# A change to a kernel

A Trainium2 kernel in raw Bass. Each change is traced through the code before it is run; then its result is given, and at the end why.

## The inputs

From the reference program:

~~~python
D_MODEL = 1024
BATCH = 1
SEQ = 512
DEPTH = 2
GRID_W = 64
CTX_LEN = 256
Q_BLOCK = 128
EPS = 1e-6
ROPE_BASE = 10000.0
H_A = 8
Q_LORA = 384
KV_LORA = 256
NOPE_A = 64
ROPE_A = 32
V_A = 64
H_B = 4
DH_B = 64
V_B = 2 * DH_B
D_FF = 2816
CONV_W = 3
QKV_B = H_B * 2 * DH_B
IN_W = Q_LORA + KV_LORA + ROPE_A + 3 * QKV_B + 2 * D_MODEL
A_HEADS = 8
HEAD_DIM = 64
A_WIDTH = A_HEADS * HEAD_DIM
IDX_HEADS = 4
IDX_DIM = 64
TOPK_MAX = 256
ATTN_SCALE = HEAD_DIM ** -0.5
IDX_SCALE = (IDX_DIM ** -0.5) * (IDX_HEADS ** -0.5)
ROPE_THETA = 500000.0
ROT_DIM = HEAD_DIM // 4
B_HEADS = 4
B_DK = 32
B_DV = 64
B_KWIDTH = B_HEADS * B_DK
B_VWIDTH = B_HEADS * B_DV
GATE_RANK = 16
GATE_TAU = 16.0
CHUNK = 64
POOL_WINDOWS = (2, 4, 8, 16)
C_GROUPS = 4
C_GROUP_DIM = 64
C_WIDTH = C_GROUPS * C_GROUP_DIM
MIX_WIDTH = A_WIDTH + B_VWIDTH + C_WIDTH
IN_WIDTH = sum(SPLIT_SIZES)
CONV_WIDTH = 3
_drawn_inputs = setup_inputs
def setup_inputs(seed=0):
    out = dict(first_inputs(seed))
    for name, value in second_inputs(seed + 1).items():
        if name != "x":
            out[name + "_2"] = value
    return out
def setup_inputs(seed=0):
    import zlib
    import numpy as np
    out = dict(_drawn_inputs(seed))
    spreads = {}
    factors = {'g_mix': 5.568,
     'g_ffn': 3.047,
     'g_q': 8.0,
     'g_kv': 8.0,
     'lam_q1': 4.593,
     'lam_k1': 4.801,
     'lam_q2': 4.577,
     'lam_k2': 5.167,
     'g_sub': 4.843,
     'conv_b': 4.653,
     'b_gate_2': 8.0,
     'gla_norm_g_2': 5.886,
     'norm2_g_2': 2.749,
     'conv_b_2': 6.677,
     'final_norm_g_2': 2.842}
    for name, (base, spread) in spreads.items():
        noise = np.random.default_rng([zlib.crc32(name.encode()), seed]).standard_normal(out[name].shape)
        drawn = base * np.exp(spread * noise) if base else spread * noise
        out[name] = __import__('jax').numpy.asarray(drawn.astype(out[name].dtype))
    for name, factor in factors.items():
        out[name] = (out[name] * factor).astype(out[name].dtype)
    return out
~~~

## The kernel

This version passes the check below. Parts that the changes do not touch are left out, as marked.

~~~python
import math
import numpy as np
import concourse.bass as bass
import concourse.mybir as mybir
from concourse.alu_op_type import AluOpType as ALU
P = 128
D = 1024
DC = D // P
CTX, SEQ = 256, 512
TOK = CTX + SEQ
LAYERS = 2
EPS = 1e-6
# ... lines 13 to 21 left out
HEADS, HD = 8, 64
IDX_HEADS = 4
TOPK = min(256, SEQ // 4)
IDX_SCALE = (HD ** -0.5) * (IDX_HEADS ** -0.5)
ROPE_THETA, ROT = 500000.0, 16
GLA_HEADS, DK, DV = 4, 32, 64
# ... lines 28 to 31 left out
QT = SEQ // P
# ... lines 33 to 92 left out
    return sum(len(range(slot, len(tiles), slots)) for tiles, slots in zip(ADA_GROUPS[1:group], ADA_SLOTS[1:])
               if slot < slots)
class Count:
    def __init__(self, n=0):
        self.n, self.i, self.per = n, None, 0
    def add(self, k=1):
        self.n += k
        return self
    def now(self, back=0, times=1):
        v = (self.n - back) * times
        return v if self.i is None else self.i * (self.per * times) + v
# ... lines 104 to 123 left out
LAT = [(CTX, SEQ)]
def roped(tiles):
    events, pending = [], None
    for name, groups, rope in tiles:
        events += [("gemm", name, g) for g in groups]
        if pending is not None:
            events.append(("rot", pending, None))
        pending = name if rope else None
    if pending is not None:
# ... lines 133 to 148 left out
    after = {("qr", 0): ("dq", 3), ("qr", 1): ("qr", 0), ("qn", 0): ("qr", 1)}
# ... lines 150 to 185 left out
            at += 1
        slots[at].append(piece)
        done += w
    return [slots[2 * i:2 * i + 2] for i in range(len(steps))]
def key_fills(l):
    units = []
    for m in range(H_B):
        units += tile_of(("dk", m), BOTH)
        if m:
            units.insert(len(units) - 1, ("rot", ("dk", m - 1), None))
    return laid_out(units + [("rot", ("dk", H_B - 1), None)], l, True)
def gate_fills(l):
    return laid_out([e for m in range(DC) for e in tile_of(("ga", m), groups_of(l))], l, False)
def closes_slab(name, g):
    kind, m = name
    if kind in ("qr", "qn"):
        return g == LAT[0] and Q_TILES.index(name) % 2 == 1
    return g == LAT[0] and (kind != "kn" or m == H_A // 2 - 1)
def indexed(t):
    return [("idx", (t, h), None) for h in range(IDX_HEADS)]
def plain(*names):
    return [("gemm", name, g) for name in names for g in LAT]
GATE_ROW, KEY_ROW = 32, 64
IN2_INDEX = (plain(("qi", 0), ("qi", 1), "kgw") + [("rot", ("qi", 0), None), ("rot", ("qi", 1), None)]
             + plain(("uc", 0)) + [("rot", "ki", None), ("turn", "wi", None)])
IN2_PLAIN = (plain(("uc", 1)) + indexed(1) + plain("qb") + indexed(2) + plain("kb") + indexed(3)
             + plain(("rb", 0), ("rb", 1)) + [("gate", "z", None)])
# ... lines 213 to 219 stand in the diff
IN2_AT = [LAYERS * (MIX_SLABS + OUT_SLABS) + BOTH_SLABS + FFN_SLABS + l * (IN2_SLABS + OUT_SLABS + FFN_SLABS)
          for l in range(LAYERS)]
POOL_SLABS = [range(n + 5, n + 20) for n in IN2_AT]
OUT2_AT = [n + IN2_SLABS for n in IN2_AT]
FFN2_AT = [n + OUT_SLABS for n in OUT2_AT]
DOWN1_AT = IN2_AT[0] - 3 * DC
OUT1_AT = [MIX_SLABS, 2 * MIX_SLABS + OUT_SLABS + BOTH_SLABS]
DOWN2_AT = [n + 2 * FC for n in FFN2_AT]
SPARE = {2: 114, OUT1_AT[0] + OUT_SLABS + 1: 84, MIX_SLABS + OUT_SLABS + BOTH_SLABS + 1: 116, OUT1_AT[1] + OUT_SLABS + 1: 104,
         OUT2_AT[0] + 2: 24, OUT2_AT[1] + 2: 24}
def place_of(n):
    return (n - sum(e < n for e in SPARE)) % SPLIT_SLOTS
def slab_before(n):
    return max(k for k in range(n - SPLIT_SLOTS - 1, n) if k not in SPARE and place_of(k) == place_of(n))
def passes_over(n, passed):
    if n - SPLIT_SLOTS - 1 in SPARE and n not in passed:
        passed.add(n)
        return True
    return False
def build(nc, wstream, ada_w, c_in, params, x_in, rope_tab, pos_in, cnt_in, ada_first, c_cols, out):
    from contextlib import ExitStack
    ctx = ExitStack()
    with ctx:
        top = [16512]
        def sb(name, shape, dt=F32, at=None):
            n = 4 * int(np.prod(shape[1:]))
            n = -(-n // 32) * 32
            if at is None:
# ... lines 248 to 347 left out
        va = ph("va", 48, [P, QT, 512])
# ... lines 349 to 381 left out
        mix = ph("mix", 0, [P, DC, SEQ])
# ... lines 383 to 385 left out
        pT2 = [ph(f"pT2{i}", 114 + 4 * i, [P, 2, SEQ]) for i in range(2)]
        top8 = ph("top8", 108, [P, 8])
        mix_hl = [ph(f"mix_hl{k}", a, [P, 2, SEQ], F32R) for k, a in enumerate((78, 82, 122, 126, 56, 66, 62, 74))]
        ps = ctx.enter_context(nc.psum_tensor("ps", [P, 8, BANK], F32))
# ... lines 390 to 404 left out
        def sem(name):
            return ctx.enter_context(nc.semaphore(name))
# ... lines 407 to 419 left out
        rows_ready = sem("rows_ready")
        mods_ready = sem("mods_ready")
        mod_ready = sem("mod_ready")
        v_lam = sem("v_lam")
        acc_taken = sem("acc_taken")
        sq_ready = sem("sq_ready")
        sq_summed = sem("sq_summed")
        sums_ready = sem("sums_ready")
        var_ready = sem("var_ready")
        root_ready = sem("root_ready")
        rstd_ready = sem("rstd_ready")
        rstd_spread = sem("rstd_spread")
        full_ready = sem("full_ready")
        hi_ready = sem("hi_ready")
        hl_ready = sem("hl_ready")
        v_step = sem("v_step")
        a_step = sem("a_step")
        x_loaded = sem("x_loaded")
        x_first = sem("x_first")
        rot_done = sem("rot_done")
        rope_in = sem("rope_in")
        far_ready = sem("far_ready")
        conv_done = sem("conv_done")
        silu_done = sem("silu_done")
        merge_done = sem("merge_done")
        gate_ready = sem("gate_ready")
        s_ready = sem("s_ready")
        s_max = sem("s_max")
        p_ready = sem("p_ready")
        p_normed = sem("p_normed")
        t_ready = sem("t_ready")
        t_taken = sem("t_taken")
        o_ready = sem("o_ready")
        o_taken = sem("o_taken")
        gate_ln = sem("gate_ln")
        lev_d = sem("lev_d")
        lev_e = sem("lev_e")
        qk_ready = sem("qk_ready")
        att_ready = sem("att_ready")
        att_off = sem("att_off")
        att_masked = sem("att_masked")
        ang_ready = sem("ang_ready")
        trig_ready = sem("trig_ready")
        idx_ready = sem("idx_ready")
        relu_ready = sem("relu_ready")
        score_step = sem("score_step")
        pool_ready = sem("pool_ready")
        g_step = sem("g_step")
        stored = sem("stored")
        final_ready = sem("final_ready")
        part_ready = sem("part_ready")
        raised_spread = sem("raised_spread")
        rs_ready = sem("rs_ready")
        tab_made = sem("tab_made")
        gl_scaled = sem("gl_scaled")
        qk_scaled = sem("qk_scaled")
        rb_scaled = sem("rb_scaled")
        search_on = sem("search_on")
        pooled = {}
        block = ctx.enter_context(nc.Block())
# ... lines 480 to 560 left out
        def _(pe):
            slab, res, sq, hl = Count(), Count(), Count(), Count()
            items, outs, norms, added = Count(), Count(), Count(), Count()
# ... lines 564 to 568 left out
            def open_acc(n, bank=None):
                res.add()
                if bank is not None:
# ... lines 572 to 575 left out
                if res.n > ACC_BANKS or res.i is not None:
# ... lines 577 to 595 left out
            def norm(segs, sums, heads=1):
                tiles = norm_sums(segs, sums, heads)
                norm_spread(0, tiles, heads)
            def norm_sums(segs, sums, heads=1):
# ... lines 600 to 602 left out
                weight = col("ones") if heads == 1 else col("headsum", 0, P)[:, 0:P:DV]
                tiles = [[c0 + t * P for c0, n in groups for t in range(n // P)] for _, groups in segs]
                count, at = sum(map(len, tiles)), 0
                for j, ((K, _), columns) in enumerate(zip(segs, tiles)):
# ... lines 607 to 612 left out
                    for c in columns:
                        o = ps[:, NORM_BANK, at * heads:(at + 1) * heads]
# ... lines 615 to 618 left out
            def norm_spread(first, count, heads=1, signal=rstd_spread):
                pe.wait_ge(rstd_ready, norms.now())
                for t in range(count):
                    j = first + t
                    for h in range(heads):
                        n = P // heads
                        mm = nc.tensor.matmul(ps[h * n:(h + 1) * n, ACC_BANKS + t // QT, (t % QT) * P:(t % QT + 1) * P],
                                              rstd[:, j * heads + h:j * heads + h + 1].to_broadcast([P, n]),
                                              col("ident", 0, P), start=True, stop=True)
                mm.then_inc(signal, 1)
            def wait_hl(n):
                hl.add(n)
                pe.wait_ge(hl_ready, hl.now())
# ... lines 632 to 642 left out
                pe.wait_ge(c_ready, 1)
                pe.wait_ge(block_loaded[b], 16)
                for k in range(DC):
                    r = slice(C_ROWS * (k % 4), C_ROWS * (k % 4) + C_ROWS)
                    mm = nc.tensor.matmul(ps[r, FIRST_BANKS[b], :], ada_c[0][:, k, :], first_w[b][:, k, :], start=k < 4,
                                          stop=k >= 4, tile_position=(0, r.start))
                mm.then_inc(block_summed, 1)
            def pick(b):
                picked.add()
                pe.wait_ge(rows_ready, picked.now())
                for q in range(FIRST_COLS // P):
                    mm = nc.tensor.matmul(ps[:, FIRST_BANKS[b], 2 * q:2 * q + 2], first_rows[b][:, q * P:(q + 1) * P],
                                          col("pick", 0, 2), start=True, stop=True)
                mm.then_inc(mods_ready, 1)
            picked = Count()
            def first_two(groups, act, beside=()):
                ws = [open_slab() for _ in groups]
                accs = [[open_acc(g[1]) for g in gs] for gs in groups]
                for k in range(DC):
                    if 1 <= k <= len(beside):
                        beside[k - 1]()
                    wait_hl(1)
                    for w, os, gs in zip(ws, accs, groups):
                        for o, g in zip(os, gs):
                            mm = product(o, w, k, act(k, g), k == 0, k == DC - 1)
                            if k == DC - 1:
                                mm.then_inc(slab_used if g == gs[-1] else acc_ready, 1)
# ... lines 670 to 675 stand in the diff
                        if s == 0:
# ... lines 677 to 684 stand in the diff
                            wait_hl(1)
                        for o, g in zip(accs[s], groups):
                            mm = product(o, ws[s], order[n], act(order[n], g), False, n == DC - 1)
                            if n == DC - 1:
                                mm.then_inc(slab_used if g == groups[-1] else part_ready, 1)
            def project(events, weight, act, perm, src, fresh=False, norm_step=None, layer=None, at=None,
                        beside=()):
                at, w = dict(at or {}), None
                if fresh:
                    names = [events[0][1], next(n for _, n, _ in events if n != events[0][1])]
                    first = [[g for kind, n, g in events if kind == "gemm" and n == name] for name in names]
                    before = res.n
                    first_two(first, act(names[0]), beside)
                    at = {names[0]: before + len(first[0]), names[1]: res.n}
                    events = events[sum(map(len, first)):]
                for kind, name, g in events:
                    if kind == "gemm":
                        t0, K, opens, closes, last = weight(name)
                        if opens and (name not in at):
                            w = open_slab()
                        gemm(w, t0, K, act(name), g, closes and g == last)
                        at[name] = res.n
                    elif kind == "idx":
                        index_logits(*name)
                    elif kind == "norm":
                        norm_step(name)
                    elif kind == "turn":
# ... lines 712 to 718 left out
                    elif kind == "gate":
# ... lines 720 to 730 left out
            placed = {}
            def mla(l):
                beside = ()
                if l == 0:
# ... lines 735 to 738 left out
                    norm_spread(0, tiles)
# ... lines 740 to 746 left out
                def step(what):
                    if what == "sums":
                        placed["tiles"] = norm_sums([(3, own_tokens(l, G)), (2, BOTH)], sumL[l])
                    elif what == "spread":
                        norm_spread(0, placed["tiles"])
# ... lines 752 to 755 left out
                def weight(name):
                    kind, m = name
                    if kind in ("qr", "qn"):
                        i = Q_TILES.index(name)
                        return 3 * (i % 2), 3, i % 2 == 0, i % 2 == 1, LAT[0]
                    if kind == "kn":
                        return 2 * m, 2, m == 0, m == H_A // 2 - 1, LAT[0]
                    return 0, DC, True, True, LAT[0]
# ... lines 764 to 799 left out
            def attend2(l, two, scores, values, fills):
# ... lines 801 to 812 left out
                def value(i):
                    pe.wait_ge(t_taken, items.now() + maps * (i + 1))
                    if outs.n + i:
                        pe.wait_ge(o_taken, outs.now() + i)
                    values(steps[i], i % 2, 6).then_inc(o_ready, 1)
# ... lines 818 to 842 left out
                outs.add(n)
# ... lines 844 to 956 left out
            def mixed(l):
# ... lines 958 to 982 left out
                for g in G:
                    o = open_acc(g[1])
                    for k in range(DC):
# ... lines 986 to 988 left out
                        elif g == G[-1] and k >= DC - H_B:
# ... lines 990 to 997 left out
                norm_spread(0, tiles // 2)
# ... lines 999 to 1002 left out
                norm_spread(tiles // 2, tiles // 2)
# ... lines 1004 to 1013 left out
                two_products(G, from_first(m_hl[l], l))
# ... lines 1015 to 1030 left out
            def chunk_norm(groups, sums, first=0, busy=True):
# ... lines 1032 to 1036 left out
                norm_spread(0, len(tiles))
                keep_busy(3 if busy else 0)
            def raised_products(two):
                sq.add(2 * DC if two else DC)
                for n in range(3):
                    w, o = open_slab(), open_acc(SEQ)
                    for k in range(DC):
                        if n == 0 and k == 0:
                            wait_hl(DC - 1)
                        elif n == 0 and k == DC - 1:
                            wait_hl(1)
                        elif n == 1 and k == 1:
                            chunk_sums(sumR[0], range(QT), 2 * DC - 3 if two else DC - 1)
                        elif n == 1 and k == 4 and two:
                            chunk_sums(sumR[1], range(QT), 1, QT)
                        elif n == 2 and k == 0:
                            norm_spread(0, 2 * QT if two else QT, signal=raised_spread)
                        mm = product(o, w, k, own(h2)(k, (0, SEQ)), k == 0, k == DC - 1)
                    mm.then_inc(slab_used, 1)
            def ffn(n, raised=False):
# ... lines 1057 to 1059 left out
                else:
                    chunk_norm(LAT, sumN[0], CTX)
# ... lines 1062 to 1078 left out
            def wait_gated(k, chunks):
                if k == 0:
                    wait_hl(chunks - 2)
                elif k >= chunks - 2:
# ... lines 1083 to 1086 left out
            def ffn_both():
                chunk_norm(BOTH, sumN[0])
                for half in range(2):
# ... lines 1090 to 1097 left out
                    for m in range(DC):
                        os = [open_acc(g[1]) for g in BOTH]
                        for k in range(HALF):
# ... lines 1101 to 1105 left out
                            for o, g in zip(os, BOTH):
# ... lines 1107 to 1109 left out
                                elif k == HALF - 1:
# ... lines 1111 to 1115 left out
            def in2(l):
                src = {"qa": qa, "ka": ka, "qi": qi}
                def projections(events, at=None):
                    project(events, lambda name: (0, DC, True, True, LAT[-1]), lambda name: own(h2),
# ... lines 1120 to 1139 left out
            def gla(l):
# ... lines 1141 to 1146 left out
                def products(p):
                    heads = [2 * p, 2 * p + 1]
# ... lines 1149 to 1152 left out
                    for bank, c, lev, j, q0, nq in ((0, P, 0, 0, 2 * P, 2 * P), (1, 0, 0, 1, 2 * P, 2 * P),
                                                    (0, 0, 1, 0, P, P), (0, 3 * P, 1, 2, 3 * P, P)):
                        for h in heads:
                            block_product(h, bank, c, lev, j * P, P, q0, nq)
                    for lev in (4, 2, 3):
                        half = HALVES[lev]
                        for j in range(QT):
                            for k0 in (0,) if lev != 3 else (0, 2 * half):
                                for h in heads:
# ... lines 1162 to 1174 left out
            def gla_values(p):
# ... lines 1176 to 1183 left out
                            nc.tensor.matmul(o[:, (j + 1) * P:SEQ], v, att_off_t[h][:, at:at + (QT - 1 - j) * P],
                                             start=False, stop=False)
                mm.then_inc(o_ready, 1)
            def dsa(l):
                wait_rot()
                n = len(STEPS_2)
                pe.wait_ge(att_off, pairs.now())
                pe.wait_ge(att_masked, pairs.now())
                def scores(i):
                    j, t = STEPS_2[i]
                    if i >= 2:
                        pe.wait_ge(s_max, maps.now() + 2 * (i - 1))
                    for a in range(2):
                        r = slice(HD * a, HD * a + HD)
                        mm = nc.tensor.matmul(ps[:, 2 * (i % 2) + a, 0:(t + 1) * P], qa[r, j, t * P:(t + 1) * P],
                                              ka[r, j, 0:(t + 1) * P], start=True, stop=True)
                    mm.then_inc(s_ready, 1)
                def turn_maps(i):
                    j, t = STEPS_2[i]
                    pe.wait_ge(p_normed, normed.now() + i + 1)
                    if i:
                        pe.wait_ge(t_taken, items.now() + i)
                    for a in range(2):
                        for k in range(t + 1):
                            mm = nc.tensor.transpose(ps[:, 4 + a, k * P:(k + 1) * P], p2[i % 3][:, a, k * P:(k + 1) * P],
                                                     col("ident", 0, P))
                    mm.then_inc(t_ready, 1)
# ... lines 1211 to 1223 stand in the diff
                    gla_values(p)
                outs.add(2)
# ... lines 1226 to 1250 stand in the diff
                if l == 0:
                    lambdas()
                mla(l)
                attn_a(l)
                token_major(h_hl, [t * P for t in range(TOK // P)], 512, 4)
                attn_b(l)
                maps.add(4 * len(steps_of(l)))
                mixed(l)
                ffn_both() if l == 0 else ffn(SEQ)
            for l in range(LAYERS):
                in2(l)
                gla(l)
                dsa(l)
                mixed2(l)
                ffn(SEQ, raised=True)
            chunk_norm(LAT, sumR[0], CTX, busy=False)
        @block.scalar
        def _(act):
            res, acc, slab, sq, full = Count(), Count(), Count(), Count(), Count()
            norms, squared, rots, items, outs = (Count() for _ in range(5))
            merges, steps, idx, spreads = (Count() for _ in range(4))
            cut, passed = Count(), set()
            copy = ACT.Copy
            def take(n, closes, bank=None):
                res.add()
                if closes:
# ... lines 1277 to 1281 left out
                return ps[:, (res.n - 1) % ACC_BANKS if bank is None else bank, 0:n]
            def bring(dst, src, func=copy, closes=False, **kw):
# ... lines 1284 to 1286 left out
            def split_high():
# ... lines 1288 to 1296 left out
                nc.scalar.activation(split_of(n)[:, 0, :], raw[:, n % RAW_SLOTS, :], copy).then_inc(hi_split, 1)
# ... lines 1298 to 1316 left out
            def roots(n, first=0):
                norms.add()
                act.wait_ge(var_ready, norms.now())
                r = rstd[:, first:first + n]
                nc.scalar.activation(r, r, ACT.Sqrt).then_inc(root_ready, 1)
# ... lines 1322 to 1331 left out
            def raise_chunk(m, gains, double=False):
# ... lines 1333 to 1335 left out
                if gains is not None and not double:
                    nc.scalar.activation(h2[:, 0, m, :], xm, ACT.Identity, scale=gains(m)).then_inc(hi_ready, 1)
                for i in range(2 if double else 1):
# ... lines 1339 to 1344 left out
                    if double and i == 0:
                        step(nc.scalar.activation(xm, xm, ACT.Identity, scale=col("g_final", m)))
                        nc.scalar.activation(h2[:, 0, m, :], xm, ACT.Identity, scale=gains(m)).then_inc(hi_ready, 1)
            def take_spread(*dsts):
                spreads.add()
                act.wait_ge(raised_spread, spreads.now())
                for i, dst in enumerate(dsts):
                    ins = nc.scalar.activation(dst[:, :], ps[:, ACC_BANKS + i, :], copy)
                ins.then_inc(rs_ready, 1)
            def highs(chunks, src, dst, groups, shift=None):
                for k in range(chunks):
                    full.add()
                    act.wait_ge(full_ready, full.now())
                    for g in groups:
                        c = slice(g[0], g[0] + g[1])
                        if shift is None:
                            ins = nc.scalar.activation(dst(k)[:, c], src(k)[:, c], copy)
                        else:
                            ins = nc.scalar.activation(dst(k)[:, c], src(k)[:, c], ACT.Identity, bias=shift(k, g))
                    ins.then_inc(hi_ready, 1)
# ... lines 1365 to 1370 left out
            def block_rows(b):
                summed.add()
                act.wait_ge(block_summed, summed.now())
                nc.scalar.activation(first_rows[b][:, :], ps[:, FIRST_BANKS[b], :], copy).then_inc(rows_ready, 1)
# ... lines 1375 to 1377 left out
            def settle(l, kind, name, g, bank=None):
                first = TOK - SEQS[l]
                if kind == "rot":
# ... lines 1381 to 1385 left out
                    elif k >= 2:
                        act.wait_ge(rot_done, k - 1)
                    bring(rot[l][rot_place(l, name, k)][:, :], o)
                else:
# ... lines 1390 to 1395 left out
                    elif kind in ("ckv", "kn", "dk"):
# ... lines 1397 to 1403 left out
            def mla(l):
# ... lines 1405 to 1412 left out
                roots(TOK // P)
# ... lines 1414 to 1426 left out
                for n, (kind, name, g) in enumerate(lora_events(l)):
# ... lines 1428 to 1431 left out
                    elif name == "squares":
                        squares(lambda k: cq[l][:, k, :], 3, [(0, SEQS[l])], sumL[l][0], sqL[l])
                        squares(lambda k: ckv[l][:, k, :], 2, BOTH, sumL[l][1], sqL[l])
                    elif name == "sums":
                        roots((SEQS[l] + TOK) // P)
# ... lines 1437 to 1444 left out
            def attend2(l, two, fills):
# ... lines 1446 to 1455 left out
                def taken(i, a):
                    nk = steps[i][2]
                    act.wait_ge(t_ready, items.now() + maps * i + a + 1)
                    if i >= 2:
                        act.wait_ge(o_ready, outs.now() + i - 1)
                    if l == 0:
                        d, o = (pT[l][i % 2][a] if two else pT_b[i % 2])[:, 0:nk], banks(4, nk)
                    elif i % 2:
# ... lines 1464 to 1466 left out
                    nc.scalar.activation(d, o, copy).then_inc(t_taken, 1)
# ... lines 1468 to 1485 left out
                outs.add(len(steps))
            maxed = Count()
            def attn_a(l):
                attend2(l, True, key_fills(l))
                act.wait_ge(o_taken, outs.now())
                act.wait_ge(rot_done, rots.now())
                for k in range(4):
                    nc.scalar.activation(oA_hl[l][0][k][:, :], qn[l][:, k, :], copy).then_inc(hi_ready, 1)
# ... lines 1494 to 1500 left out
            def token_major(n, width, slabs, dst, scale=None):
                for _ in range(slabs - 1):
                    pass_slab()
                for t in range(n):
                    o, last = take(width, t == n - 1, bank=t if n > ACC_BANKS else None), t == n - 1
                    if scale is None:
# ... lines 1507 to 1509 left out
            def mixed(l):
# ... lines 1511 to 1513 left out
                act.wait_ge(o_taken, outs.now())
# ... lines 1515 to 1533 left out
                roots(H_B * SEQS[l] // P)
# ... lines 1535 to 1560 left out
            def merged_high(l, k):
                act.wait_ge(merge_done, merges.now() + k + 1)
                nc.scalar.activation(m_hl[l][:, 0, k, :], ga[l][:, k, :], copy).then_inc(hi_ready, 1)
            def which(g):
                return slice(0, 1) if g[0] == CTX else slice(1, 2)
            def ffn(l, n):
                roots(n // P)
# ... lines 1568 to 1579 left out
            def gated(m, n):
# ... lines 1581 to 1583 left out
                nc.scalar.activation(g_hl[:, 0, m, 0:n], cb[:, 0:n], copy).then_inc(hi_ready, 1)
            def ffn2(l):
                for m in range(FC):
# ... lines 1587 to 1589 left out
                    if m == 0:
                        roots(QT)
# ... lines 1592 to 1613 left out
            def ffn_both(l):
                roots(TOK // P)
                split_high()
                highs(DC, lambda k: unN[k % 2], lambda k: h2w[:, 0, k, :], BOTH, lambda k, g: mod[:, l, 3 * DC + k, which(g)])
                def tile(m, j):
# ... lines 1619 to 1628 left out
                    nc.scalar.activation(gw_hl[:, 0, m, :], cbw[:, :], copy).then_inc(hi_ready, 1)
# ... lines 1630 to 1653 left out
            def in2(l):
# ... lines 1655 to 1659 left out
                def gemm(name):
                    o = take(SEQ, True)
                    if name == "kgw":
                        nc.scalar.activation(ki[KEY_ROW:P, :], o[KEY_ROW:P, :], copy)
                        nc.scalar.activation(ki[0:P - KEY_ROW, :], o[KEY_ROW:P, :], copy)
                        nc.scalar.activation(wi_rows[0:IDX_HEADS, :], o[0:IDX_HEADS, :], copy, scale=IDX_SCALE)
                        r = slice(GATE_ROW, GATE_ROW + GATE_RANK)
                        bring(wi_rows[r, :], o[r, :], closes=True)
                    elif isinstance(name, str):
                        bring(whole[name][:, :], o, closes=True)
                    elif name[0] == "uc":
                        bring(uc[:, name[1], PAD:], o, closes=True)
                    elif name[0] == "qa":
                        bring(qa[:, name[1], :], o, closes=True, scale=-HD ** -0.5)
                    else:
                        bring(dsts[name[0]][:, name[1], :], o, closes=True)
                def projections(events, j, beside=None):
                    for kind, name, g in events:
                        if kind == "idx":
                            index_relu(*name)
                        elif kind == "gemm":
                            gemm(name)
                        elif kind == "turn":
# ... lines 1683 to 1686 left out
                        elif kind == "gate":
                            bring(z, take(SEQ, False), ACT.Identity, bias=col(f"b_gate{l}"))
                        else:
# ... lines 1690 to 1695 left out
                            if beside is not None:
# ... lines 1697 to 1699 left out
                roots(QT)
                if l == 0:
                    roots(QT, QT)
# ... lines 1703 to 1713 left out
                token_major(QT, 512, 1, lambda t: va[:, t, :], inv)
# ... lines 1715 to 1729 left out
                nc.scalar.activation(relu[t % 2][h][:, 0:nk], ps[:, ACC_BANKS + h, 0:nk], ACT.Relu).then_inc(relu_ready, 1)
            pairs, levels = Count(), Count()
            def mix_high(k):
                nc.scalar.activation(mix_hl[k][:, 0, :], mix[:, k, :], copy).then_inc(hi_ready, 1)
            def gla(l):
                for c in range(2):
                    bring(mix[:, 6 + c, :], take(SEQ, False), ACT.Identity, scale=col(f"pool_scale{l}", c))
                act.wait_ge(acc_taken, res.now())
                act.wait_ge(qk_ready, (l + 1) * 10)
                for k in (6, 7):
                    mix_high(k)
                split_high()
                for p in range(2):
                    pairs.add()
                    act.wait_ge(att_ready, pairs.now())
                    for h in range(2):
                        ins = nc.scalar.activation(att_off_t[2 * p + h][:, :], banks(3 * h, 6 * P), copy)
                    ins.then_inc(att_off, 1)
                act.wait_ge(rb_scaled, l + 1)
                nc.scalar.activation(rb[:, :, :], rb[:, :, :], ACT.Silu).then_inc(silu_done, 1)
            def dsa(l):
                n = len(STEPS_2)
                def exps(i):
                    nk, st = (STEPS_2[i][1] + 1) * P, stat[:, i % 2, :]
                    for a in range(2):
                        act.wait_ge(s_max, maxed.now() + 2 * i + a + 1)
                        p = p2[i % 3][:, a, 0:nk]
# ... lines 1757 to 1764 stand in the diff
                    outs.add()
                    act.wait_ge(o_taken, outs.now())
                    squares(lambda _: mix[:, 4 + p, :], 1, [(0, SEQ)], sumG[p], None)
                for i in range(n):
                    nk = (STEPS_2[i][1] + 1) * P
                    if i + 2 < n and longest(i):
                        exps(i + 2)
                    act.wait_ge(t_ready, items.now() + i + 1)
# ... lines 1773 to 1786 stand in the diff
                    act.wait_ge(full_ready, full.now())
                    mix_high(k)
                for m in range(DC):
                    pass_slab()
                    raise_chunk(m, lambda m: col(f"norm2{l}", m))
            for l in range(LAYERS):
                if l == 0:
                    silu_c(0)
                    lambdas()
                mla(l)
                attn_a(l)
                attn_b(l)
                mixed(l)
                ffn_both(l) if l == 0 else ffn(l, SEQ)
            for l in range(LAYERS):
                in2(l)
                gla(l)
                dsa(l)
                mixed2(l)
                ffn2(l)
            roots(QT)
        @block.vector
        def _(dve):
            res, vs, sqs, norms, his, added, ada = (Count() for _ in range(7))
            outs, silus, merges = Count(), Count(), Count()
            idx, pairs, levels, measured, tables = Count(), Count(), Count(), Count(), Count()
# ... lines 1813 to 1843 left out
            def inverse(segs, sums, ring, heads=1):
                add_squares(segs, sums, ring)
                reciprocal_roots(segs, heads)
                wait_spread()
            def add_squares(segs, sums, ring):
                for j, (K, groups, _) in enumerate(segs):
# ... lines 1850 to 1858 left out
            def reciprocal_roots(segs, heads=1):
                reciprocal_of(segs, heads)
                refined_roots(segs, heads)
            def reciprocal_of(segs, heads=1):
# ... lines 1863 to 1865 left out
                for _, groups, n_feat in segs:
                    tiles = sum(n for _, n in groups) // P
                    n = tiles * heads
# ... lines 1869 to 1872 left out
            def refined_roots(segs, heads=1):
                at = sum(n for _, groups, _ in segs for _, n in groups) // P * heads
                r, t = rstd[:, 0:at], newton[:, 0:at]
                dve.wait_ge(root_ready, norms.now())
                v(nc.vector.tensor_tensor(t, r, r, ALU.mult))
                v(nc.vector.tensor_tensor(t, t, ms[:, 0:at], ALU.mult))
                v(nc.vector.tensor_scalar(t, t, -0.5, 1.5, ALU.mult, ALU.add))
                nc.vector.tensor_tensor(r, r, t, ALU.mult).then_inc(rstd_ready, 1)
# ... lines 1881 to 1886 left out
            def low(src, dst, shift=None):
                dve.wait_ge(hi_ready, his.add().now())
                if shift is None:
                    ins = nc.vector.tensor_tensor(dst[1], src, dst[0].bitcast(F32), ALU.subtract)
                else:
                    for c, value in shift:
                        ins = nc.vector.scalar_tensor_tensor(dst[1][:, c], src[:, c], value, dst[0][:, c].bitcast(F32),
                                                             ALU.add, ALU.subtract)
                ins.then_inc(hl_ready, 1)
            def norm(segs, sums, ring, un):
                inverse([seg[0:3] for seg in segs], sums, ring)
                scale_rows(segs, un)
            def scale_rows(segs, un):
                at, j, last = 0, 0, None
                for K, groups, _, src, gains, shift, dst in segs:
                    c = span(groups)
                    for k in range(K):
                        u = un[j % 2]
                        if his.n:
                            dve.wait_ge(hl_ready, his.now())
# ... lines 1907 to 1912 left out
                        if last is not None:
                            low(*last)
                        shifts = None if shift is None else [
# ... lines 1916 to 1919 left out
                low(*last)
# ... lines 1921 to 1933 left out
            def raised_low(m, gains, sums):
                if gains is not None:
                    dve.wait_ge(hi_ready, his.add().now())
                    nc.vector.scalar_tensor_tensor(h2[:, 1, m, :], x[:, m, CTX:TOK], gains(m), h2[:, 0, m, :].bitcast(F32),
                                                   ALU.mult, ALU.subtract).then_inc(hl_ready, 1)
# ... lines 1939 to 1996 left out
            def free_place():
                dve.wait_ge(hl_ready, his.now())
# ... lines 1999 to 2040 left out
            def turn(l, name):
# ... lines 2042 to 2046 left out
                elif kind == "qr":
                    dst, tab = qr[l][:, m, SEQS[l] - SEQ:], ropeA[l]
                elif kind == "dq":
# ... lines 2050 to 2054 left out
            def settle(l, kind, name, g):
# ... lines 2056 to 2058 left out
                elif closes_slab(name, g):
                    split_low()
            def mla(l):
# ... lines 2062 to 2080 left out
                segs = lora_segments(l)
                brief = [seg[0:3] for seg in segs]
                for kind, name, g in lora_events(l):
                    if kind != "norm":
                        settle(l, kind, name, g)
                    elif name == "squares":
                        add_squares(brief, sumL[l], sqL[l])
                    elif name == "sums":
                        reciprocal_roots(brief)
                    else:
                        wait_spread()
                        scale_rows(segs, unL[l])
# ... lines 2093 to 2104 left out
            def attend2(l, normalise, output, fills, far=False):
# ... lines 2106 to 2112 left out
                def out_tile(i):
                    dve.wait_ge(o_ready, outs.now() + i + 1)
                    output(steps[i], 6).then_inc(o_taken, 1)
# ... lines 2116 to 2123 left out
                for i in range(len(steps)):
# ... lines 2125 to 2130 left out
                    if i >= 1:
                        fill(i - 1)
                        out_tile(i - 1)
                fill(len(steps) - 1)
                out_tile(len(steps) - 1)
                scored.add(len(steps))
                exped.add(2 * len(steps))
                outs.add(len(steps))
            def attn_a(l):
# ... lines 2140 to 2150 left out
                for k in range(4):
                    if k == 3:
                        dve.wait_ge(hl_ready, his.now())
                    low(qn[l][:, k, :], (oA_hl[l][0][k][:, :], oA_hl[l][1][k][:, :]))
# ... lines 2155 to 2169 left out
            def mixed(l):
# ... lines 2171 to 2194 left out
                def merged_low(k):
                    dve.wait_ge(merge_done, merges.now() + merged.now())
                    low(ga[l][:, k, :], (m_hl[l][:, 0, k, :], m_hl[l][:, 1, k, :]))
# ... lines 2198 to 2258 left out
            def gated(m, other):
# ... lines 2260 to 2263 left out
                low(cb[:, 0:n], [g_hl[:, p, m, 0:n] for p in range(2)])
# ... lines 2265 to 2269 left out
            def take_residual(m, g, gate, slab):
                res.add()
                if slab is None:
# ... lines 2273 to 2276 left out
                if gate is None:
# ... lines 2278 to 2301 left out
            def down(first, l, gains, sums, turns):
                for m in range(DC):
                    split_low(2)
                    take_residual(m, LAT[0], None if l is None else mod[:, l, 5 * DC + m, 0:1], first + 3 * m + 2)
# ... lines 2306 to 2310 left out
            def ffn_both(l):
# ... lines 2312 to 2314 left out
                def tile(m, j, chunk):
# ... lines 2316 to 2326 left out
                    low(cbw[:, :], [gw_hl[:, p, chunk, :] for p in range(2)])
# ... lines 2328 to 2389 left out
            def in2(l):
                dsts = {"qa": qa, "ka": ka, "qi": qi}
                def results(events, j, beside=None):
                    for kind, name, g in events:
# ... lines 2394 to 2398 left out
                        elif kind == "rot":
# ... lines 2400 to 2402 left out
                            if beside is not None:
# ... lines 2404 to 2495 left out
            def mix_low(k):
                low(mix[:, k, :], (mix_hl[k][:, 0, :], mix_hl[k][:, 1, :]))
            def gla(l):
                res.add(2)
                for k in (6, 7):
                    mix_low(k)
                causal = col("gla_mask", 0, P).unsqueeze(1).to_broadcast([P, QT, P])
                blocks = lambda t: t.rearrange("p (j i) -> p j i", i=P)
                dve.wait_ge(rot_done, rots.now())
                for p in range(2):
                    pairs.add()
                    dve.wait_ge(att_ready, pairs.now())
                    for h in range(2):
                        ins = nc.vector.tensor_tensor(blocks(att_diag[2 * p + h][:, :]), blocks(ps[:, 3 * h + 2, :]), causal,
                                                      ALU.mult)
                    ins.then_inc(att_masked, 1)
            def dsa(l):
                n = len(STEPS_2)
                segs = [(1, [(0, SEQ)], DV)] * 2
                def maxima(i):
                    t = STEPS_2[i][1]
                    nk, st = (t + 1) * P, stat[:, i % 2, :]
                    dve.wait_ge(s_ready, scored.now() + i + 1)
                    for a in range(2):
                        nc.vector.tensor_tensor_reduce(out=p2[i % 3][:, a, 0:nk], in0=ps[:, 2 * (i % 2) + a, 0:nk],
                                                       in1=far[:, t, 0:nk], scale=1.0, scalar=-TAKEN, op0=ALU.add,
                                                       op1=ALU.min, accum_out=st[:, a:a + 1]).then_inc(s_max, 1)
                def normalise(i):
                    nk, st = (STEPS_2[i][1] + 1) * P, stat[:, i % 2, :]
                    dve.wait_ge(p_ready, exped.now() + 2 * (i + 1))
                    v(nc.vector.reciprocal(st[:, 4:6], st[:, 2:4]))
                    for a in range(2):
# ... lines 2528 to 2537 stand in the diff
                for p in range(2):
                    outs.add()
                    dve.wait_ge(o_ready, outs.now())
                    nc.vector.tensor_copy(mix[:, 4 + p, :], ps[:, 6 + p, :]).then_inc(o_taken, 1)
                for i in range(n):
# ... lines 2543 to 2562 stand in the diff
                wait_spread()
                for k in range(2):
                    v(nc.vector.scalar_tensor_tensor(unG[k][:, :], mix[:, 4 + k, :], col(f"gla_g{l}", k),
                                                     spread(ACC_BANKS, k * QT, SEQ), ALU.mult, ALU.mult))
                    nc.vector.tensor_tensor(mix[:, 4 + k, :], unG[k][:, :], rb[:, k, :], ALU.mult).then_inc(full_ready, 1)
                for k in (4, 5):
                    mix_low(k)
                for m in range(DC):
                    take_residual(m, LAT[0], None, OUT2_AT[l] + m)
                    split_low()
                    raised_low(m, lambda m: col(f"norm2{l}", m), 1)
            for l in range(LAYERS):
                if l == 0:
                    start()
                mla(l)
                attn_a(l)
                attn_b(l)
                mixed(l)
                ffn_both(l) if l == 0 else ffn(l, SEQ)
            for l in range(LAYERS):
                in2(l)
                gla(l)
                dsa(l)
                mixed2(l)
                ffn2(l)
            last_norm()
        @block.gpsimd
# ... lines 2590 to 2673 left out
def constants():
# ... lines 2675 to 2679 left out
    c["perm_2"] = swap_matrix(ROT, ROT // 2, HD)
# ... lines 2681 to 2687 left out
    for b in range(0, P, HD):
# ... lines 2689 to 2725 left out
def weight_stream(a):
# ... lines 2727 to 2796 left out
    for l in range(LAYERS):
# ... lines 2798 to 2803 left out
        parts[:, span(KEY_ROW, HD)] = w[:, span(1792, HD)]
# ... lines 2805 to 2850 left out
~~~

## The check

Each version is built for the chip and then run in the instruction-level simulator with its race detector on. The run must end, and the outputs must be finite and agree with the reference within bounds. A version can fail by a data race, a semaphore race, a deadlock, NaN or inf, wrong values, a read of memory that it has not written, or a refusal by the build. The simulator fills memory that was never written with NaN and refuses most reads of bytes that still belong to an earlier tile.

## Change 1, to the kernel above

~~~diff
--- before.py
+++ after.py
@@ -213,7 +213,7 @@
 IN2_ROPED = roped([((name, m), LAT, True) for name in ("qa", "ka") for m in range(HEADS * HD // P)])
 INDEX_ROTS, IN2_ROTS = 3, 3 + 2 * HEADS * HD // P
 STEPS_2 = [(j, t) for j in range(HEADS // 2) for t in range(QT)]
-NORM_STEP = len(STEPS_2) - 3
+NORM_STEP = 2
 def longest(i):
     return STEPS_2[i][1] == QT - 1
 MIX_ORDER = (6, 7, 0, 1, 2, 3, 4, 5)
@@ -670,6 +670,8 @@
             def two_products(groups, act, order=range(DC), between=None):
                 ws, accs, early = [], [], DC - 2
                 for s in range(2):
+                    if s and between is not None:
+                        between()
                     ws.append(open_slab())
                     accs.append([open_acc(g[1]) for g in groups])
                     for n in range(early):
@@ -677,8 +679,6 @@
                             wait_hl(1)
                         for o, g in zip(accs[s], groups):
                             product(o, ws[s], order[n], act(order[n], g), n == 0, False)
-                if between is not None:
-                    between()
                 for s in range(2):
                     for n in range(early, DC):
                         if s == 0:
@@ -1211,13 +1211,18 @@
                 def value(i):
                     j, t = STEPS_2[i]
                     pe.wait_ge(t_taken, items.now() + i + 1)
-                    pe.wait_ge(o_taken, outs.now() + max(i - 1, 0))
+                    if t == 0 and j < 2:
+                        pe.wait_ge(o_taken, outs.now() - 1 + j)
+                    elif t == 0:
+                        pe.wait_ge(hl_ready, hl.now() + 2 + j - 1)
                     for k in range(t + 1):
                         for a in range(2):
                             h = 2 * j + a
-                            mm = nc.tensor.matmul(ps[HD * a:HD * a + HD, 6 + i % 2, 0:P], va[:, k, h * HD:(h + 1) * HD],
-                                                  pT2[i % 2][:, a, k * P:(k + 1) * P], start=k == 0, stop=k == t)
-                    mm.then_inc(o_ready, 1)
+                            mm = nc.tensor.matmul(ps[HD * a:HD * a + HD, 6 + j % 2, t * P:(t + 1) * P],
+                                                  va[:, k, h * HD:(h + 1) * HD], pT2[i % 2][:, a, k * P:(k + 1) * P],
+                                                  start=k == 0, stop=k == t)
+                    if longest(i):
+                        mm.then_inc(o_ready, 1)
                 scores(0)
                 scores(1)
                 for p in range(2):
@@ -1226,25 +1231,23 @@
                 for i in range(n):
                     if i + 2 < n:
                         scores(i + 2)
-                    if i == NORM_STEP + 1:
+                    if STEPS_2[i - 1] == (1, 0):
                         pe.wait_ge(var_ready, norms.now())
                     if i:
                         value(i - 1)
                     if i == NORM_STEP:
-                        pe.wait_ge(o_taken, outs.now() + i - 1)
+                        pe.wait_ge(o_taken, outs.now())
                         placed["tiles"] = norm_sums([(1, [(0, SEQ)])] * 2, sumG, heads=2)
                     turn_maps(i)
                 value(n - 1)
                 items.add(n)
                 normed.add(n)
                 exped.add(2 * n)
-                outs.add(n)
+                outs.add(HEADS // 2)
                 maps.add(2 * n)
             def mixed2(l):
-                norm_spread(0, placed["tiles"], heads=2)
-                pe.wait_ge(o_taken, outs.now())
                 act = lambda k, g: (mix_hl[k][:, 0, :], mix_hl[k][:, 1, :])
-                two_products(LAT, act, MIX_ORDER)
+                two_products(LAT, act, MIX_ORDER, lambda: norm_spread(0, placed["tiles"], heads=2))
                 for _ in range(2, DC):
                     gemm(open_slab(), 0, DC, act, (0, SEQ), True)
             for l in range(LAYERS):
@@ -1757,8 +1760,8 @@
                         nc.scalar.activation(p, p, ACT.Exp, bias=st[:, a:a + 1], scale=-1.0,
                                              accum_out=st[:, 2 + a:3 + a]).then_inc(p_ready, 1)
                 def high(j):
-                    act.wait_ge(o_taken, outs.now() + QT * (j + 1))
-                    mix_high(j)
+                    act.wait_ge(o_ready, outs.now() + j + 1)
+                    nc.scalar.activation(mix_hl[j][:, 0, :], ps[:, 6 + j % 2, :], copy).then_inc(hi_ready, 1)
                 exps(0)
                 exps(1)
                 for p in range(2):
@@ -1773,14 +1776,13 @@
                     nc.scalar.activation(pT2[i % 2][:, :, 0:nk], ps[:, 4:6, 0:nk], copy).then_inc(t_taken, 1)
                     if i + 2 < n and not longest(i):
                         exps(i + 2)
-                    if i == NORM_STEP:
-                        roots(2 * 2 * QT)
                     if i and i % QT == 0:
                         high(i // QT - 1)
                 high(n // QT - 1)
+                roots(2 * 2 * QT)
                 items.add(n)
                 maxed.add(2 * n)
-                outs.add(n)
+                outs.add(HEADS // 2)
             def mixed2(l):
                 for k in (4, 5):
                     full.add()
@@ -2528,10 +2530,8 @@
                         p = p2[i % 3][:, a, 0:nk]
                         ins = nc.vector.tensor_scalar(p, p, st[:, 4 + a:5 + a], None, ALU.mult)
                     ins.then_inc(p_normed, 1)
-                def out_tile(i):
-                    j, t = STEPS_2[i]
-                    dve.wait_ge(o_ready, outs.now() + i + 1)
-                    nc.vector.tensor_copy(mix[:, j, t * P:(t + 1) * P], ps[:, 6 + i % 2, 0:P]).then_inc(o_taken, 1)
+                def rest(j):
+                    low(ps[:, 6 + j % 2, :], (mix_hl[j][:, 0, :], mix_hl[j][:, 1, :]))
                 maxima(0)
                 maxima(1)
                 split_low()
@@ -2543,20 +2543,16 @@
                     normalise(i)
                     if i + 2 < n:
                         maxima(i + 2)
-                    if i:
-                        out_tile(i - 1)
-                        if i % QT == 1 and i > 1:
-                            mix_low(i // QT - 1)
+                    if i > 1 and i % QT == 1:
+                        rest(i // QT - 1)
                     if i == NORM_STEP:
                         add_squares(segs, sumG, None)
                         reciprocal_of(segs, heads=2)
-                    elif i == NORM_STEP + 1:
-                        refined_roots(segs, heads=2)
-                out_tile(n - 1)
-                mix_low(n // QT - 1)
+                rest(n // QT - 1)
+                refined_roots(segs, heads=2)
                 scored.add(n)
                 exped.add(2 * n)
-                outs.add(n)
+                outs.add(HEADS // 2)
             def mixed2(l):
                 silus.add()
                 dve.wait_ge(silu_done, silus.now())
~~~

### Trace

1. Hunks in order.
   - `NORM_STEP` goes from 13 to 2 (`STEPS_2` has 16 entries, `QT` is 4).
   - `two_products`: `between()` moves from after both early passes to just before the second slab is opened.
   - PE `value`: output goes to `ps[:, 6 + j % 2, t*P:(t+1)*P]` instead of a 128-column tile at bank `6 + i % 2`. Its waits become `o_taken` for j<2 and `hl_ready` for j>=2, and `o_ready` is incremented only at t=3.
   - PE loop: the `var_ready` wait moves to i=5, the wait before `norm_sums` becomes `o_taken >= outs.now()`, and the closing add becomes `outs.add(4)`.
   - PE `mixed2`: the `o_taken` wait goes, and `norm_spread` becomes the `between` callback.
   - ACT: `high` reads PSUM after `o_ready`, `roots` moves behind the loop, and the add becomes `outs.add(4)`.
   - DVE: `out_tile` is replaced by `rest`, `refined_roots` moves behind the loop, and the add becomes `outs.add(4)`.

2. Does early normalisation hang at i=2? PE issues `scores(4)` and `value(1)`, waits `o_taken >= outs.now()` (both GLA copies), then runs `norm_sums`. DVE at i=2 does `normalise(2)`, whose exps ACT issues at i=0 after `t_ready` +1, then `maxima(4)`, whose scores PE has already issued, then `add_squares` and `reciprocal_of`. ACT ran both `squares` before its loop. Each side finds its partner already issued, so there is no cycle here.

3. Which bank do the sums use? The definition of `NORM_BANK` is left out. The old order put `norm_sums` after `value(12)` (bank 6) and waited `var_ready` before `value(13)` (bank 7), which points to bank 7. In the new code `STEPS_2[i - 1] == (1, 0)` holds at i=5 only (at i=0 the index -1 gives (3,3)). That wait stands before `value(4)`, the first write of bank 7 after the sums, so the bank is guarded.

4. Accumulation inside one bank: four t groups share bank `6 + j % 2`. Each has `start=k == 0` and closes before the next t opens. By the Trainium skill's PSUM page, `first_mm` clears bits over the bank and the written quadrants, not data, so finished columns survive. The two a halves sit in different quadrants. For i=3 (j=0, t=3), k runs 0..3 into columns 384..511 and the last matmul increments `o_ready`. Matmuls complete in program order (TensorE page), so `o_ready` covers all four tiles.

5. Bank reuse in the first pair of steps: j=0 waits `outs.now() - 1`, the p=0 copy out of bank 6. j=1 waits `outs.now()`, the p=1 copy out of bank 7. For j=2 the wait is `hl.now() + 3`: the two `mix_low` calls for k=6 and 7 in `gla` give +2 and `rest(0)` gives +3. For j=3 it is +4, `rest(1)`. PE consumes those counts only later, in `two_products`, where `MIX_ORDER` begins with 6, 7. `rest` follows `high` through the `hi_ready` wait in `low`, so both readers of the bank are finished when PE overwrites it.

6. Operands and order of `rest`: `low(ps[...], ...)` subtracts an SBUF tensor from one PSUM tensor, which is one PSUM input and legal for VectorE. ACT reads the bank first, and DVE waits `hi_ready` before it reads the same bank, so they do not collide. ACT `high(0)` at i=4 needs `value(3)`, which PE issues at its i=4 before `turn_maps(4)`. DVE calls `rest(0)` at i=5, and PE needs it at i=9. The wait chain moves forward.

7. Tail of layer 0: ACT runs `high(3)`, then `roots`; DVE runs `rest(3)`, then `refined_roots` on `root_ready`. PE runs the six early products of slab 0 (6, 7, 0..3), whose `wait_hl` counts come from the two `mix_low` calls in `gla` and the four rests, then `norm_spread` on `rstd_ready`. That writes banks 4 and 5, taking `ACC_BANKS` as 4 from the four `index_relu` banks; their last transpose was taken before `value(15)`. DVE's `wait_spread` follows `refined_roots`. Chunks 4 and 5 come only in the late pass. Layer 0 gets through on the printed lines.

8. Does removing `out_tile` leave every counter equal to its semaphore? The removed line ended `.then_inc(o_taken, 1)`, 16 per layer, matched by `outs.add(n)`. `rest` calls `low`, whose body ends `ins.then_inc(hl_ready, 1)`; it never touches `o_taken`. In the new `dsa`, `o_taken` receives only the two `tensor_copy(mix[:, 4 + p, :], ...)` increments. `o_ready` receives two from `gla_values` and four from `value`. All three engines nevertheless add 2 + 4 to `outs`.

9. Counting by hand: let X be `outs`, `o_ready` and `o_taken` before layer 0's `dsa`. After it `o_ready` is X+6 and each `outs` is X+6, but `o_taken` is X+2. Layer 1 on ACT, p=0: `outs.add()` gives X+7, then `act.wait_ge(o_taken, outs.now())`. DVE can lift `o_taken` to X+3 with p=0 and X+4 with p=1, both gated on `o_ready` X+7 and X+8, which `gla_values` can supply. The value X+7 never arrives.

10. Is there a later producer? DVE continues into its loop. After `exps(0)` and `exps(1)` ACT sits at the `o_taken` wait and never reaches `exps(2)`, so DVE stops in `normalise(2)`. PE for its part needs `o_taken >= X+7` in `value(0)` at i=1. No printed instruction in `dsa` raises `o_taken` further. The left-out lines are unchanged, and the old totals balanced with exactly the 16 increments now lost.

11. Could the mismatch already bite in layer 0? There every wait on `o_taken` asks for at most X+2, which arrives, so the stall begins in layer 1 (`LAYERS = 2`).

12. Weighing: the bank sharing, early normalisation and operand changes hold on the printed lines. The certain fault is the counter: `outs` advances by four per layer for `o_taken` increments that no longer exist. ACT and PE should block in the second layer's `dsa` on every schedule, and the forecast is a hang.

Verdict before the run: it deadlocks (chance of passing: 4 in 100).

### Result

The version deadlocked.

~~~text
DeadlockException: Deadlock detected!
simulate(): machine quiescent with 17 timeline(s) still parked — deadlock:
  core 0 I-13340: parked on SemWait { wait: SyncWait { sync_type: semaphore, id: 154, ant_name: Some("t_taken"), wait_mode: sem_ge_imm, wait_value: Some(137), wait_reg: None }, receive_overhead_ns: 12 }
  core 0 I-18636: parked on SemWait { wait: SyncWait { sync_type: semaphore, id: 156, ant_name: Some("o_taken"), wait_mode: sem_ge_imm, wait_value: Some(87), wait_reg: None }, receive_overhead_ns: 4 }
  core 0 I-24542: parked on SemWait { wait: SyncWait { sync_type: semaphore, id: 151, ant_name: Some("p_ready"), wait_mode: sem_ge_imm, wait_value: Some(198), wait_reg: None }, receive_overhead_ns: 7 }
[cut]
~~~

## Trying a fix

Step 9 found it: `o_taken` 87 is ACT's X+7 with X = 80, while `p_ready` 198 is DVE's `normalise(2)` and `t_taken` 137 is PE's `value(0)`, both behind ACT. PE's `outs` must count `o_taken` alone; ACT must subtract four per earlier layer there.

~~~diff
--- before.py
+++ after.py
@@ -1244,5 +1244,4 @@
                 normed.add(n)
                 exped.add(2 * n)
-                outs.add(HEADS // 2)
                 maps.add(2 * n)
             def mixed2(l):
@@ -1767,5 +1766,5 @@
                 for p in range(2):
                     outs.add()
-                    act.wait_ge(o_taken, outs.now())
+                    act.wait_ge(o_taken, outs.now() - l * (HEADS // 2))
                     squares(lambda _: mix[:, 4 + p, :], 1, [(0, SEQ)], sumG[p], None)
                 for i in range(n):
~~~

In layer 1 ACT now asks `o_taken` for X+3 and X+4, the two copies, and PE asks for the same. ACT's `high` and DVE keep the `o_ready` base X+6. The risks are a left-out wait on the old totals in another queue, or a fault that shows only after layer 1's `dsa`. Layer 0 ran the same order to its end, so a pass is likely. Chance of passing: 85 in 100.

The patched version passed the check.

The run confirms that both `outs` edits suffice in the simulator; it was not run on a chip, and neither edit was tested alone. The patch cures the fault and gives up no overlap and no part of the change. The try's "must" is too strong: raising `o_taken` in DVE for each pair would also balance the counts. The try's naming of engines is an inference from the semaphores and counts, since the message names none. Left-out lines, such as those of `gla_values`, were not read; that they need no edit rests on the pass.

## Why change 1 failed

The value that a wait asks for must follow the increments of the semaphore it waits on. One count can serve two semaphores only while both rise by the same amount, or where the value the wait asks for allows for the difference, as in the patched ACT wait. The rule comes from the code: before the change, each layer's 16 steps raised `o_ready` in `value` and `o_taken` in `out_tile`, and `outs.add(n)` matched both. The four pair signals now raise only `o_ready`. PE's `outs`, which the printed lines test only against `o_taken`, advanced by four as well, so it needed its own edit. A chip would hang too: the Trainium skill's page on hangs lists unsatisfiable semaphore waits as a cause.

The trace in hindsight. The forecast was right, and steps 8 to 10 decided it. In step 10 PE's need for X+7 is real, but `value(0)` waits for `t_taken` first. Step 3 rested on the left-out `NORM_BANK` and step 7 on `ACC_BANKS` being 4. The patched version keeps the bank sharing, the early sums and `rest`, so those doubts are settled for the simulator only.

To carry over. When an edit removes the instructions that raise one of two semaphores sharing a counter, recount each semaphore's increments against every counter that its waits use, and test the first wait after the totals part, which here stands in the second layer.
